# A change to a kernel

A Trainium2 kernel in raw Bass. Each change is traced through the code before it is run; then its result is given, and at the end why.

## The inputs

From the reference program:

~~~python
D_MODEL = 1024
BATCH = 1
SEQ = 1024
DEPTH = 1
CHUNK = 64
D_MIX = D_MODEL
M_HEADS = 4
M_WIDTH = D_MIX // 2
M_HEAD_DIM = M_WIDTH // M_HEADS
CONV_K = 4
A_HEADS = 4
A_WIDTH = D_MIX - M_WIDTH
A_VDIM = A_WIDTH // A_HEADS
A_QKDIM = A_VDIM // 2
D_IN = 4 * M_WIDTH + 2 * M_HEADS + 3 * A_WIDTH
N_BUCKETS = 32
MAX_DISTANCE = 128
Q_BLOCK = 128
N_EXPERTS = 32
TOP_K = 4
D_FF = D_MODEL
SWIGLU_LIMIT = 7.0
SWIGLU_ALPHA = 1.702
EXPERT_BLOCK = 128
EPS = 1e-5
kernel_name = "hybrid_mlstm_diffattn_moe_block"
_drawn_inputs = setup_inputs
def setup_inputs(seed: int = 0) -> dict:
    key = jax.random.key(seed)
    ks = jax.random.split(key, 24)
    f32 = jnp.float32
    nrm = lambda k, s, sc: jax.random.normal(k, s, f32) * sc
    gate_b = jnp.concatenate([
        nrm(ks[5], (DEPTH, M_HEADS), 0.1),
        3.0 + 3.0 * jax.random.uniform(ks[6], (DEPTH, M_HEADS), f32)], axis=-1)
    return {
        "x": jax.random.normal(ks[0], (BATCH, SEQ, D_MODEL), f32),
        "rel_bias": nrm(ks[1], (N_BUCKETS, A_HEADS), 0.5),
        "norm1_g": 1.0 + nrm(ks[2], (DEPTH, D_MODEL), 0.02),
        "w_in": nrm(ks[3], (DEPTH, D_MODEL, D_IN), D_MODEL ** -0.5),
        "conv_w": nrm(ks[4], (DEPTH, CONV_K, 2 * M_WIDTH), CONV_K ** -0.5),
        "conv_b": nrm(ks[7], (DEPTH, 2 * M_WIDTH), 0.01),
        "gate_b": gate_b,
        "mlstm_norm_g": 1.0 + nrm(ks[8], (DEPTH, M_WIDTH), 0.02),
        "lam_q1": nrm(ks[9], (DEPTH, A_QKDIM), 0.1),
        "lam_k1": nrm(ks[10], (DEPTH, A_QKDIM), 0.1),
        "lam_q2": nrm(ks[11], (DEPTH, A_QKDIM), 0.1),
        "lam_k2": nrm(ks[12], (DEPTH, A_QKDIM), 0.1),
        "diff_norm_g": 1.0 + nrm(ks[13], (DEPTH, A_VDIM), 0.02),
        "w_out": nrm(ks[14], (DEPTH, D_MIX, D_MODEL), D_MIX ** -0.5),
        "norm2_g": 1.0 + nrm(ks[15], (DEPTH, D_MODEL), 0.02),
        "router_w": nrm(ks[16], (DEPTH, D_MODEL, N_EXPERTS), D_MODEL ** -0.5),
        "router_b": nrm(ks[17], (DEPTH, N_EXPERTS), 0.01),
        "w_gu": nrm(ks[18], (DEPTH, N_EXPERTS, D_MODEL, 2 * D_FF), D_MODEL ** -0.5),
        "b_gu": nrm(ks[19], (DEPTH, N_EXPERTS, 2 * D_FF), 0.01),
        "w_down": nrm(ks[20], (DEPTH, N_EXPERTS, D_FF, D_MODEL), D_FF ** -0.5),
        "b_down": nrm(ks[21], (DEPTH, N_EXPERTS, D_MODEL), 0.01),
        "final_g": 1.0 + nrm(ks[22], (D_MODEL,), 0.02),
    }
def setup_inputs(seed=0):
    import zlib
    import numpy as np
    out = dict(_drawn_inputs(seed))
    spreads = {}
    factors = {'conv_b': 3.311, 'lam_k1': 4.294, 'b_gu': 8.0, 'b_down': 8.0, 'final_g': 2.824}
    for name, (base, spread) in spreads.items():
        noise = np.random.default_rng([zlib.crc32(name.encode()), seed]).standard_normal(out[name].shape)
        drawn = base * np.exp(spread * noise) if base else spread * noise
        out[name] = __import__('jax').numpy.asarray(drawn.astype(out[name].dtype))
    for name, factor in factors.items():
        out[name] = (out[name] * factor).astype(out[name].dtype)
    return out
~~~

## The kernel

This version passes the check below. Parts that the changes do not touch are left out, as marked.

~~~python
from contextlib import ExitStack
import numpy as np
import concourse.bass as bass
from concourse import mybir
F32 = mybir.dt.float32
F32R = mybir.dt.float32r
I32 = mybir.dt.int32
U32 = mybir.dt.uint32
ACT = mybir.ActivationFunctionType
ALU = mybir.AluOpType
X = mybir.AxisListType.X
P = 128
SEQ = 1024
D_MODEL = 1024
NT = SEQ // P
# ... lines 16 to 18 left out
QKD = 64
CONV_K = 4
N_BUCKETS = 32
MAX_DISTANCE = 128
CHUNK = 64
N_REL = 3 * P - 1
# ... lines 25 to 28 left out
N_EXPERTS = 32
# ... lines 30 to 33 left out
ds = bass.ds
class Steps:
    def __init__(self, sem, per=1, credit=0):
        self.sem, self.per, self.credit = sem, per, credit
    def at(self, turn, k):
        return turn * self.per + (self.credit + k)
# ... lines 40 to 59 left out
def constants():
    f = np.float32
    p = np.arange(P)
    tables = {
# ... lines 64 to 73 left out
        "route_consts": {
            "before": (p[:, None] < p[None, :]).astype(f),
            "upto": (p[:, None] <= p[None, :]).astype(f),
            "unused": np.broadcast_to(np.stack([np.arange(2 * P) + SEQ, np.zeros(2 * P)], axis=1).reshape(1, -1).astype(f), (P, 4 * P)),
            "expert": np.broadcast_to(np.arange(N_EXPERTS, dtype=f), (P, N_EXPERTS)),
            "region": np.broadcast_to(np.arange(N_EXPERTS, dtype=f) * SEQ, (P, N_EXPERTS)),
            "index": np.broadcast_to(np.arange(64, dtype=f), (P, 64)),
            "pick": (p[:, None] % N_EXPERTS == np.arange(N_EXPERTS)[None, :]).astype(f),
# ... lines 82 to 84 left out
    arrays, at = {}, {}
    for table, c in tables.items():
        at[table], n = {}, 0
        for name, v in c.items():
            at[table][name] = (n, n + v.shape[1])
            n += v.shape[1]
        arrays[table] = np.ascontiguousarray(np.concatenate([v.astype(f) for v in c.values()], axis=1))
# ... lines 92 to 117 left out
def norm_and_project(nc, k):
    S = k.steps
# ... lines 120 to 140 left out
    low = S("u_low")
# ... lines 142 to 156 left out
    with ExitStack() as c:
# ... lines 158 to 160 left out
        table = sb("table", [N_BUCKETS, HEADS])
        tabs = sb("tabs", [N_BUCKETS, HEADS, P])
        rows = k.raw_store[2][:, 0:HEADS * N_REL].rearrange("p (h n) -> p h n", n=N_REL)
# ... lines 164 to 177 left out
        uf = [k.raw_store[0][:, p * SEQ:(p + 1) * SEQ].rearrange("p (a b) -> p a b", b=P) for p in range(2)]
        ff, t2, cumf, mm = [xt[0:HEADS, n, :] for n in range(4)]
        packed = k.raw_store[2][:, 0:SEQ]
# ... lines 181 to 195 left out
        def _(sp):
# ... lines 197 to 211 left out
            sp.dma_start(table[:, :], k.d["rel_bias"]).then_inc(tables_loaded, 16)
# ... lines 213 to 221 left out
            sp.dma_start(k.bias_rows.rearrange("h p n -> p h n"), rows[:, :, :]).then_inc(rows_stored, 16)
# ... lines 223 to 243 left out
        def _(pe):
# ... lines 245 to 250 left out
            def product(j):
                g, t, p = ORDER[j]
                past(pe, low, t + 1)
# ... lines 254 to 301 left out
        def _(act):
# ... lines 303 to 310 left out
            def split(t):
                past(act, weighted, t + 1)
                nc.scalar.activation(k.u_high[:, :, t * P:(t + 1) * P], uf[t % 2], ACT.Copy).then_inc(high.sem, 1)
            def split_weights(g, p, q):
# ... lines 315 to 318 left out
                nc.scalar.activation(wh[p][:, at, 0:n], raw[p][:, at, 0:n], ACT.Copy).then_inc(w_high.sem, 1)
            def copy(j):
# ... lines 321 to 323 left out
                if g == 0 and p == 0:
                    past(act, pads, 1)
                    nc.scalar.activation(gp[:, t, :, 0:HEADS], a[:, HALF:HALF + GATES].rearrange("p (a b) -> p a b", b=HEADS), ACT.Copy)
                nc.scalar.activation(k.tok[:, t, g, 2 * p:2 * p + 2, 0:HD], a[:, 0:HALF].rearrange("p (h d) -> p h d", d=HD),
                                     ACT.Copy).then_inc(copied.sem, 1)
# ... lines 329 to 365 left out
            nc.scalar.activation(li, gacc[32:32 + HEADS, :], ACT.Copy).then_inc(g_act.sem, 1)
# ... lines 367 to 379 left out
            nc.scalar.activation(k.wc_h0[:, :, :], k.wc_raw[:, :, :], ACT.Copy).then_inc(k.wc_high.sem, 1)
# ... lines 381 to 383 left out
            nc.scalar.activation(k.a_col[:, :, :], gt[:, :, 0:HEADS], ACT.Copy)
# ... lines 385 to 394 left out
        def _(dve):
# ... lines 396 to 402 left out
            def weight(t):
                past(dve, x_turned, t + 1)
                past(dve, low, t - 1)
                dve.tensor_tensor(uf[t % 2], turned[t % 2][:, :, :], k.g1[:, :, None].broadcast_to([P, KT, P]),
                                  ALU.mult).then_inc(weighted.sem, 1)
            def split(t):
                past(dve, high, t + 1)
                at = slice(t * P, (t + 1) * P)
                dve.tensor_tensor(k.u_low[:, :, at], uf[t % 2], k.u_high[:, :, at], ALU.subtract).then_inc(low.sem, 1)
# ... lines 412 to 415 left out
            def bias_row(h):
                past(dve, row_made, h + 1)
                dve.tensor_copy(rows[:, h, :], pr[:, 0:N_REL]).then_inc(rows_out.sem, 1)
# ... lines 419 to 434 left out
            dve.tensor_copy(tabs[:, :, :], table[:, :, None].broadcast_to([N_BUCKETS, HEADS, P])).then_inc(setup_chain, 1)
# ... lines 436 to 454 left out
            dve.tensor_copy(k.far[:, :], rows[:, :, 0]).then_inc(setup_chain, 1)
# ... lines 456 to 487 left out
            dve.tensor_tensor(pk(32), mprev[:, :, None].broadcast_to([HEADS, NT, P]), mt, ALU.subtract).then_inc(g_dve.sem, 1)
            past(dve, g_dve, step.next())
            dve.tensor_tensor(pk(64), row(t1), mt[:, :, P - 1:P].broadcast_to([HEADS, NT, P]), ALU.subtract).then_inc(g_dve.sem, 1)
# ... lines 491 to 512 left out
def past(eng, steps, n):
    if n > 0:
        eng.wait_ge(steps.sem, n)
# ... lines 516 to 522 left out
    at, n = {}, 0
# ... lines 524 to 531 left out
def heads(nc, k):
    S = k.steps
# ... lines 534 to 568 left out
    with ExitStack() as c:
        sb = lambda n, s, d=F32: c.enter_context(nc.sbuf_tensor(n, s, d))
        two = range(2)
# ... lines 572 to 575 left out
        cx = r2[:, 0:CONV_K - 1 + SEQ]
        qT = [r0[:, 0:SEQ], sb("qT1", [P, SEQ])]
        kT = [r0[:, SEQ:2 * SEQ], sb("kT1", [P, SEQ])]
        ak = [r1[:, 0:SEQ], sb("ak1", [P, SEQ])]
        aq = sb("aq", [P, SEQ])
# ... lines 581 to 584 left out
        oall = [r2[:, SEQ + 4:SEQ + 4 + NT * VW].rearrange("p (t d) -> p t d", d=VW), sb("oall1", [P, NT, VW])]
# ... lines 586 to 588 left out
        pm = [sb(f"pm{m}", [P, SEQ]) for m in two]
# ... lines 590 to 597 left out
        big = c.enter_context(nc.psum_tensor("big", [P, 2, SEQ], F32))
# ... lines 599 to 656 left out
        def _(pe):
# ... lines 658 to 670 left out
            def scores(g):
# ... lines 672 to 676 left out
                for a in range(0, n, 512):
                    cols = slice(a, min(a + 512, n))
                    for m in two:
                        rows = slice(m * QKD, (m + 1) * QKD)
                        last = pe.matmul(big[:, m, cols], aq[rows, at], ak[h % 2][rows, cols], start=True, stop=True)
# ... lines 682 to 753 left out
        def _(act):
            def high(n):
                past(act, w_loaded, 16 * (n + 1))
                past(act, unit_made, 8 * (n // 4) + free_at(n))
                nc.scalar.activation(wh[buffer_of(n // 4, n % 4)][:, :, :], raw[:, :, :], ACT.Copy).then_inc(w_high.sem, 1)
            def out(u):
# ... lines 760 to 770 left out
                nc.scalar.activation(dst, unit_bank(u)[:, :], ACT.Copy).then_inc(unit_out.sem, 1)
# ... lines 772 to 781 left out
            def keys(g):
# ... lines 783 to 786 left out
                nc.scalar.activation(kw[:, :], k_ps, ACT.Copy, scale=k.wk_col[:, t, h:h + 1]).then_inc(kw_ready.sem, 1)
            def copy_quad(g, a, b):
# ... lines 789 to 791 left out
                nc.scalar.activation(pdT[:, a:b, :].rearrange("p n q -> p (n q)"),
                                     turn_ps[:, 0:(b - a) * P], ACT.Copy).then_inc(turned_out.sem, 1)
# ... lines 794 to 802 left out
            def out_num(g):
                h, t = divmod(g, NT)
                past(act, niu, g + 1)
                nc.scalar.activation(oall[h % 2][:, t, 0:HD + 1], n_ps, ACT.Copy).then_inc(n_out.sem, 1)
            def out_values(g):
# ... lines 808 to 813 left out
                nc.scalar.activation(aall[:, t, :], pv_ps, ACT.Copy, scale=r).then_inc(pv_out.sem, 1)
# ... lines 815 to 819 left out
            def copy_mix(h, j, half):
                past(act, turned, turn_at["mix", h, j, half] + 1)
                past(act, mix_stored[half], 16 * (2 * h + 1 - j))
                nc.scalar.activation(mixT[:, half, :], turn_ps[:, :], ACT.Copy,
# ... lines 824 to 875 left out
        def _(dve):
            step = Chain()
            def low(n):
                p = buffer_of(n // 4, n % 4)
                past(dve, w_high, n + 1)
                past(dve, unit_made, 8 * (n // 4) + free_at(n))
                dve.tensor_tensor(wl[p][:, :, :], raw[:, :, :], wh[p][:, :, :], ALU.subtract).then_inc(w_low.sem, 1)
            def conv(h, j, taps):
                w = lambda n: k.conv_w[:, j * HEADS + h, n:n + 1]
                y = (qT, kT)[j][h % 2]
                for n in taps:
                    if n == 0:
                        past(dve, unit_out, 8 * h + (2, 5)[j])
                        ins = dve.tensor_scalar(y[:, :], cx[:, 0:SEQ], w(0), None, ALU.mult)
                    else:
                        ins = dve.scalar_tensor_tensor(out=y[:, :], in0=cx[:, n:n + SEQ], scalar=w(n), in1=y[:, :],
# ... lines 892 to 910 left out
            def maxima(g):
# ... lines 912 to 916 left out
                dve.tensor_tensor(b, b, k.near[:, h, None, 2 * P - near:].broadcast_to([P, 2, near]), ALU.add).then_inc(chain, 1)
# ... lines 918 to 921 left out
            def states(g):
# ... lines 923 to 925 left out
                if t == 0:
                    dve.tensor_copy(cst[:, 0:HD + 1], u_ps).then_inc(state.sem, 1)
                    dve.sem_inc(o_ready.sem, 1)
# ... lines 929 to 969 left out
            def tail_scale(h, j):
                if j:
# ... lines 972 to 976 left out
                    dve.tensor_tensor(a, a, hrs[:, 1, :, None].broadcast_to([P, NT, HD]), ALU.mult).then_inc(mixed.sem, 1)
                    dve.tensor_tensor(den[:, :, 0], den[:, :, 0], hrs[:, 0, :], ALU.mult).then_inc(chain, 1)
                    dve.wait_ge(chain, step.next())
                else:
                    o = oall[h % 2][:, :, 0:HD]
                    dve.tensor_tensor(o, o, den[:, :, :].broadcast_to([P, NT, HD]), ALU.mult).then_inc(mixed.sem, 1)
# ... lines 983 to 989 left out
            def early(h, t):
# ... lines 991 to 993 left out
                elif n < TILES:
                    low(n)
# ... lines 996 to 1004 left out
            def late(h, t):
# ... lines 1006 to 1008 left out
                if t == 0 and h > 0 and n < TILES:
                    low(n)
# ... lines 1011 to 1014 left out
            low(1)
            arg_e(0, 0)
            low(2)
            conv(0, 0, range(CONV_K))
            low(3)
            conv(0, 1, range(CONV_K))
            low(4)
# ... lines 1022 to 1034 left out
class Kit:
    def __init__(self, nc, ctx, d, const_at):
        self.nc, self.ctx, self.d, self.const_at = nc, ctx, d, const_at
        self.passed = self.sem("waits_passed")
    def sb(self, name, shape, dt=F32):
        return self.ctx.enter_context(self.nc.sbuf_tensor(name, shape, dt))
    def name_consts(self, table, tile):
        for name, (a, b) in self.const_at[table].items():
# ... lines 1043 to 1045 left out
    def steps(self, name, per=1, credit=0):
        return Steps(self.sem(name), per, credit)
def front(nc, k):
    k.mix_dram = nc.dram_tensor("mix_dram", (2 * HEADS, P, SEQ), F32, kind="Internal").ap()
    k.m_dram = nc.dram_tensor("m_dram", (HEADS, SEQ), F32, kind="Internal").ap()
    setup(nc, k)
    with ExitStack() as c:
        sb = lambda n, s, d=F32: c.enter_context(nc.sbuf_tensor(n, s, d))
        k.u_high = sb("u_high", [P, KT, SEQ], F32R)
        k.u_low = sb("u_low", [P, KT, SEQ], F32R)
# ... lines 1056 to 1063 left out
        k.wc_raw = r1[:, SEQ:2 * SEQ].rearrange("p (a b) -> p a b", b=P)
        k.wo_loaded = k.steps("wo_prefetched", 16)
        k.wo_raw = [r[:, half * SEQ:half * SEQ + D_MODEL] for r in k.raw_store for half in range(2)]
        k.wc_h0 = sb("wc_h0", [P, KT, P], F32R)
        k.wc_l0 = sb("wc_l0", [P, KT, P], F32R)
        k.wc_loaded, k.wc_high, k.wc_low = k.steps("wc_loaded", 16), k.steps("wc_high"), k.steps("wc_low")
# ... lines 1070 to 1072 left out
HALF_ROWS = P // 2
SPARE = 2 * P
MOST = SEQ // P
CH = 12
# ... lines 1077 to 1083 left out
def mix_and_route(nc, k):
    S = k.steps
# ... lines 1086 to 1113 left out
    earlier = S("earlier", 2)
# ... lines 1115 to 1121 left out
    items = k.sem("items_chain")
# ... lines 1123 to 1125 left out
    with ExitStack() as c:
# ... lines 1127 to 1129 left out
        b_raw = [k.raw[4 + n // 2][0:2 * N_EXPERTS, 2 * (n % 2):2 * (n % 2) + 2, :].rearrange("p a b -> p (a b)") for n in range(3)]
        b_hi = k.raw[5][0:2 * N_EXPERTS, 2:4, :].rearrange("p a b -> p (a b)").bitcast(F32R)
# ... lines 1132 to 1134 left out
        rw = sb("rw", [P, KT, N_EXPERTS])
        rb = sb("rb", [P, N_EXPERTS])
        blank = sb("blank", [P, 4 * P], I32)
        two = range(2)
# ... lines 1139 to 1146 left out
        lg = sb("lg", [P, N_EXPERTS])
        t8 = sb("t8", [P, 8])
        i8 = sb("i8", [P, 8], U32)
# ... lines 1150 to 1153 left out
        oh = sb("oh", [P, TOP_K, N_EXPERTS])
        ohb = sb("ohb", [P, TOP_K, N_EXPERTS])
        mask = sb("mask", [P, N_EXPERTS])
        macc = sb("macc", [P, N_EXPERTS])
        base = sb("base", [P, 1, N_EXPERTS])
# ... lines 1159 to 1162 left out
        it = sb("it", [N_EXPERTS, 16])
        iv = sb("iv", [N_EXPERTS, 3 * ITEMS + 1])
        iw = sb("iw", [N_EXPERTS, 3 * ITEMS])
# ... lines 1166 to 1170 left out
        E = N_EXPERTS
# ... lines 1172 to 1181 left out
        def _(sp):
            for p in range(2):
                sp.sem_inc(stored[p].sem, stored[p].credit)
            def load_mix(i, p):
                sp.dma_start(mx[p][:, :, :], k.mix_dram[:, :, ds((2 * i + p) * P, P)].rearrange("k p n -> p k n")
                             ).then_inc(loaded[p].sem, 16)
            def load_x(i, p):
                sp.dma_start(ht[p][:, :], x_tiles[ds(2 * i + p, 1)].rearrange("o p d -> (o p) d")).then_inc(x_loaded[p].sem, 16)
# ... lines 1190 to 1199 left out
            for q in range(2):
                for n in range(3):
                    sp.dma_start(b_raw[n][q * N_EXPERTS:(q + 1) * N_EXPERTS, :],
                                 k.d["b_experts"].rearrange("e g n -> e (g n)")[:, n * 1024:(n + 1) * 1024]).then_inc(b_loaded.sem, 16)
            sp.wait_ge(blanks.sem, blanks.at(0, 2))
            sp.dma_start(k.slot_table[0:N_EXPERTS * SEQ].rearrange("(p n) o -> p (n o)", p=P), blank[:, :]).then_inc(blank_stored.sem, 16)
            sp.dma_start(k.slot_table[N_EXPERTS * SEQ:].rearrange("(p n) o -> p (n o)", p=16), blank[0:16, 0:8]).then_inc(blank_stored.sem, 16)
            for n in range(SPARE // P):
                for rows in (k.h_dram, k.u2_dram):
                    sp.dma_start(rows[SEQ + n * P:SEQ + (n + 1) * P, :], zrow[:, :]).then_inc(rows_stored.sem, 16)
            def pair(i):
                for p in two:
# ... lines 1212 to 1215 left out
                    at = ds((2 * i + p) * P, P)
# ... lines 1217 to 1233 left out
        def _(act):
            act.sem_inc(m_high.sem, m_high.credit)
            act.sem_inc(u_copied.sem, u_copied.credit)
            def high(i, p):
                act.wait_ge(gated.sem, gated.at(i, p + 1))
                act.wait_ge(o_made.sem, o_made.at(i, p - 1))
                nc.scalar.activation(mh[p][:, :, :], mx[p][:, :, :], ACT.Copy).then_inc(m_high.sem, 1)
# ... lines 1241 to 1250 left out
            def pair(i):
                for p in two:
# ... lines 1253 to 1258 left out
                    nc.scalar.activation(uT[:, :, :], t_ps[:, :, :], ACT.Copy).then_inc(u_copied.sem, 1)
# ... lines 1260 to 1265 left out
            for n in range(KT):
                if n == len(k.wo_raw):
                    past(act, w_loaded, 16 * (KT - n))
                nc.scalar.activation(wh[:, n, :], raw(n), ACT.Copy).then_inc(w_high.sem, 1)
# ... lines 1270 to 1273 left out
        def _(pe):
            pe.sem_inc(logits.sem, logits.credit)
            pe.sem_inc(o_made.sem, o_made.credit)
            pe.sem_inc(u_turned.sem, u_turned.credit)
# ... lines 1278 to 1329 left out
        def _(dve):
            dve.sem_inc(top.sem, top.credit)
            dve.sem_inc(rstd_ready.sem, rstd_ready.credit)
            step = Chain(PER)
            dve.sem_inc(m_low.sem, m_low.credit)
            dve.sem_inc(h_ready.sem, h_ready.credit)
# ... lines 1336 to 1341 left out
            def open_gates(i, p):
                dve.wait_ge(loaded[p].sem, loaded[p].at(i, 16))
                at = ds((2 * i + p) * P, P)
                dve.tensor_tensor(mx[p][:, 0:HEADS, :], mx[p][:, 0:HEADS, :], k.o_gate[:, :, at],
                                  ALU.mult).then_inc(gated.sem, 1)
            def low(i, p):
                dve.wait_ge(m_high.sem, m_high.at(i, p + 1))
                dve.tensor_tensor(ml[p][:, :, :], mx[p][:, :, :], mh[p][:, :, :], ALU.subtract).then_inc(m_low.sem, 1)
            def slots(i, p, b):
# ... lines 1351 to 1354 left out
                dve.tensor_tensor(ohb[:, :, :], oh[:, :, :], base[:, :, :].broadcast_to([P, TOP_K, E]), ALU.mult).then_inc(chain, 1)
# ... lines 1356 to 1370 left out
            def pair(i):
                step.turn(i)
                for p in two:
# ... lines 1374 to 1377 left out
                    if not is_last(i):
                        low(i + 1, p)
# ... lines 1380 to 1384 left out
                    dve.sem_inc(k.passed, 1)
# ... lines 1386 to 1410 left out
                dve.sem_inc(chain, step.left())
            open_gates(0, 0)
            low(0, 0)
# ... lines 1414 to 1417 left out
            low(0, 1)
# ... lines 1419 to 1458 left out
            dve.tensor_scalar(it[:, 5:6], k.c["self"][0:E, :], float(SEQ), None, ALU.mult).then_inc(items, 1)
# ... lines 1460 to 1477 left out
        def _(pool):
            pool.sem_inc(pairs_sent.sem, pairs_sent.credit)
            pool.memset(k.bias[2 * N_EXPERTS:, :].bitcast(F32), 0.0)
            pool.wait_ge(b_loaded.sem, b_loaded.at(0, 96))
            hi, lo = slice(0, N_EXPERTS), slice(N_EXPERTS, 2 * N_EXPERTS)
# ... lines 1483 to 1488 left out
                pool.tensor_tensor(k.bias[lo, n * 1024:(n + 1) * 1024], b_raw[n][lo, :], b_hi[lo, :],
                                   ALU.subtract).then_inc(b_parts.sem, 1)
            pool.wait_ge(b_parts.sem, b_parts.at(0, 3))
            pool.wait_ge(blank_stored.sem, blank_stored.at(0, 32))
            with pool.Fori(0, NT // 2) as i:
                for p in two:
                    pool.wait_ge(slot_ready.sem, slot_ready.at(i, p + 1))
                    pool.sem_inc(k.passed, 1)
                    for n in range(TOP_K):
                        pool.indirect_dma_start(
                            out=k.slot_table, out_offset=bass.IndirectOffsetOnAxis(ap=si[p][:, n:n + 1].bitcast(U32), axis=0),
                            in_=pair_of[p][:, n, :], in_offset=None).then_inc(scattered[p].sem, 16)
                    pool.wait_ge(scattered[p].sem, scattered[p].at(i, 64))
                    pool.sem_inc(pairs_sent.sem, 1)
            first_rows(nc, k, pool, m_low, stored, rows_stored)
ITEM_STEPS = 19
# ... lines 1505 to 1524 stand in the diff
    raw_loaded = k.raw_loaded
    h_split = S("w_high_split", CH)
    l_split = S("w_low_split", CH - len(POOL_CHUNKS), credit=5)
    l_split_pool = S("w_low_split_pool", len(POOL_CHUNKS), credit=2)
    parts_used = S("parts_used", CH, credit=1)
    idx_loaded, xg_loaded = k.idx_loaded, k.xg_loaded
    pairs_kept = S("next_pairs_kept", 1, credit=2)
    x_turned = S("xg_turned", 2, credit=1)
    x_high = S("xg_high", 2, credit=1)
    x_low = S("xg_low", 2, credit=1)
    sel_ready = S("expert_picked", 1)
    gu_read = S("gate_up_read", 4)
    folded = S("second_high_copied", 6)
    y_read = S("y_read", 2, credit=2)
    gate_ready = S("gate_clamped", 4)
    sig_ready = S("sigmoid_ready", 4)
    up_ready = S("second_up_clamped", 4)
    act_ready = S("act_ready", 4, credit=1)
    act_turned = S("act_turned", 4, credit=2)
    a_high = S("act_high", 4)
    a_low = S("act_low", 4, credit=1)
    y_stored = S("y_stored", 32)
    rows_added = S("rows_added", 1)
    mine_ready = S("mine_ready", 1)
    with ExitStack() as c:
        sb = lambda n, s, d=F32: c.enter_context(nc.sbuf_tensor(n, s, d))
        ps = lambda n, s: c.enter_context(nc.psum_tensor(n, s, F32))
        bias, raw = k.bias, k.raw
        wh = [sb(f"wh{s}", [P, 4, 512], F32R) for s in range(HIGHS)]
        wl = [sb(f"wl{s}", [P, 4, 512], F32R) for s in range(LOWS)]
        table = k.pairs
        ahead = sb("pairs_next", [P, 2, 2], I32)
        mine = sb("pairs_mine", [P, 2, 2], I32)
        xg = k.xg
        xh, xl = sb("xh", [P, KT, P], F32R), sb("xl", [P, KT, P], F32R)
        ah, al = sb("ah", [P, KT, P], F32R), sb("al", [P, KT, P], F32R)
        xb = sb("xb", [P, KT, P], F32R)
        ab = sb("ab", [P, KT, P], F32R)
        sel = sb("sel", [P, 2, P], F32R)
        tg = sb("tg", [P, 2, 256])
        uc = sb("uc", [P, 2, 256])
        hh = sb("hh", [H, 512])
        av = [sb(f"av{s}", [P, 2, 256]) for s in range(2)]
        y = sb("y", [P, 2, D_MODEL])
# ... lines 1569 to 1572 left out
        count = lambda eng: eng.value_load(k.items[0:1, 3 * ITEMS:3 * ITEMS + 1], min_val=1, max_val=ITEMS - 2)
        gate = lambda rows, b: mine[rows, b, 1:2].bitcast(F32)
        def low_done(i, ch):
            turns, own = divmod(ch, CH)
            on_pool = own in POOL_CHUNKS
            steps = l_split_pool if on_pool else l_split
            before = sum((c in POOL_CHUNKS) == on_pool for c in range(own + 1))
            return steps.sem, steps.at(i, turns * steps.per + before)
        @block.sync
        def _(sp):
            def chunk(i, e, ch):
                sp.wait_ge(*low_done(i, ch - RAW))
                sp.dma_start(raw[ch % RAW][:, :, :], k.d["w_experts"][ds(e, 1), ch % CH].rearrange("o p k n -> (o p) k n")
                             ).then_inc(raw_loaded[ch % RAW].sem, 16)
            items = count(sp)
            with sp.Fori(0, items) as i:
                e = sp.value_load(k.items[0:1, ds(i, 1)], min_val=0, max_val=N_EXPERTS - 1)
                for ch in range(RAW, CH):
                    chunk(i, e, ch)
                e = sp.value_load(k.items[0:1, ds(i + 1, 1)], min_val=0, max_val=N_EXPERTS - 1)
                for ch in range(CH, CH + RAW):
                    chunk(i, e, ch)
            for s in range(RAW):
                sp.wait_ge(raw_loaded[s].sem, raw_loaded[s].at(items, 16))
            sp.sem_inc(k.passed, 1)
# ... lines 1598 to 1609 stand in the diff
            pool.tensor_tensor(wl[ch % LOWS][:, :, :], raw[ch % RAW][:, :, :], wh[ch % HIGHS][:, :, :],
                               ALU.subtract).then_inc(l_split_pool.sem, 1)
        @block.gpsimd
        def _(pool):
# ... lines 1614 to 1647 stand in the diff
                def add(b, rows, n):
                    pool.indirect_dma_start(
                        out=k.h_dram, out_offset=bass.IndirectOffsetOnAxis(ap=mine[rows, b, 0:1].bitcast(U32), axis=0),
                        in_=y[rows, b, :], in_offset=None, compute_op=ALU.add).then_inc(y_stored.sem, n)
                with pool.If(both > 0):
                    add(0, slice(0, P), 16)
                    add(1, slice(0, H), 16)
                with pool.Else():
# ... lines 1656 to 1664 stand in the diff
                both = eng.value_load(k.items[0:1, ds(i + 2 * ITEMS, 1)], min_val=0, max_val=1)
                with eng.If(both > 0):
                    body(i, 2)
                with eng.Else():
                    body(i, 1)
        @block.tensor
        def _(pe):
            pe.sem_inc(parts_used.sem, parts_used.credit)
            def turn(b):
                for n in range(KT):
                    last = pe.transpose(x_ps[:, n, :], xg[b][:, n * P:(n + 1) * P], k.c["ident"])
                last.then_inc(x_turned.sem, 1)
            def turn_next(i):
                pe.wait_ge(xg_loaded.sem, xg_loaded.at(i, 64))
                turn(0)
            def turn_act(i, g, blocks):
                pe.wait_ge(act_ready.sem, act_ready.at(i, g + 1))
# ... lines 1682 to 1686 left out
            def biases(i, g, blocks):
# ... lines 1688 to 1691 left out
                for b in range(blocks):
                    pe.matmul(acc[g % 2][b][:, :], sel[:, b, :], bias[:, g * 512:(g + 1) * 512], start=True, stop=False)
# ... lines 1694 to 1707 left out
            def second_block(ch):
# ... lines 1709 to 1712 left out
                for kk in range(4):
                    n = half * 4 + kk
                    pe.matmul(out[0:H, :], both[:, n, H:], w_lo[:, kk, :], start=False, stop=False)
                    last = pe.matmul(out[:, :], both[:, n, :], w_hi[:, kk, :], start=False, stop=half == 1 and kk == 3)
                return last
            def products(i, ch, blocks):
# ... lines 1719 to 1723 left out
                last.then_inc(parts_used.sem, 1)
            def item(i, blocks):
# ... lines 1726 to 1728 left out
                else:
                    pe.sem_inc(x_turned.sem, 1)
                pe.wait_ge(sel_ready.sem, sel_ready.at(i, 1))
                if blocks == 2:
# ... lines 1733 to 1736 left out
                    for ch in range(2):
                        second_block(ch).then_inc(parts_used.sem, 1)
# ... lines 1739 to 1741 left out
                        turn_act(i, (ch - 3) // 2, blocks)
                pe.wait_ge(a_low.sem, a_low.at(i, 2))
                products(i, 8, blocks)
                turn_next(i)
                products(i, 9, blocks)
                turn_act(i, 3, blocks)
                products(i, 10, blocks)
                products(i, 11, blocks)
            pe.sem_inc(act_turned.sem, act_turned.credit)
            pe.wait_ge(pairs_kept.sem, pairs_kept.at(0, 0))
            pe.wait_ge(xg_loaded.sem, xg_loaded.at(0, 32))
            turn(0)
            per_item(pe, item)
        @block.scalar
        def _(act):
            def high(i, ch):
                act.wait_ge(raw_loaded[ch % RAW].sem, raw_loaded[ch % RAW].at(i, 16 * (ch // RAW + 1)))
# ... lines 1759 to 1764 stand in the diff
                return nc.scalar.activation(xb[:, :, H:], x_ps[:, :, 0:H], ACT.Copy)
            def high_next(i):
                act.wait_ge(x_turned.sem, x_turned.at(i, 2))
                copy_x(0).then_inc(x_high.sem, 1)
            def high_second(i):
                act.wait_ge(x_turned.sem, x_turned.at(i, 1))
                copy_x(1).then_inc(x_high.sem, 1)
            def fold_high(i, g):
                act.wait_ge(parts_used.sem, parts_used.at(i, LAST_CHUNK[g] + 1))
                if g == 0:
                    act.wait_ge(y_read.sem, y_read.at(i, 0))
                else:
                    act.wait_ge(gate_ready.sem, gate_ready.at(i, g))
                    act.wait_ge(up_ready.sem, up_ready.at(i, g))
                nc.scalar.activation(hh[:, :], acc[g % 2][1][H:, :], ACT.Copy).then_inc(folded.sem, 1)
            def silu(i, g, blocks):
                act.wait_ge(gate_ready.sem, gate_ready.at(i, g + 1))
                nc.scalar.activation(tg[:, 0:blocks, :], tg[:, 0:blocks, :], ACT.Silu,
                                     scale=ALPHA).then_inc(sig_ready.sem, 1)
            def high_act(i, g, blocks):
                act.wait_ge(act_turned.sem, act_turned.at(i, g + 1))
                if g == 0:
                    act.wait_ge(parts_used.sem, parts_used.at(i, 0))
                last = nc.scalar.activation(ah[:, 2 * g:2 * g + 2, :], a_ps[:, 0, :, :], ACT.Copy, scale=1.0 / ALPHA)
                if blocks == 2:
                    last = nc.scalar.activation(ab[:, 2 * g:2 * g + 2, H:], a_ps[:, 1, :, 0:H], ACT.Copy,
                                                scale=1.0 / ALPHA)
                last.then_inc(a_high.sem, 1)
            def out(i, half, blocks):
                act.wait_ge(parts_used.sem, parts_used.at(i, LAST_CHUNK[4 + half] + 1))
                act.wait_ge(rows_added.sem, rows_added.at(i, 1))
                act.wait_ge(mine_ready.sem, mine_ready.at(i, 1))
                first = nc.scalar.activation(y[:, 0, half * 512:half * 512 + 512], acc[half][0][:, :], ACT.Copy,
                                             scale=gate(slice(0, P), 0))
                if blocks == 1:
                    first.then_inc(y_read.sem, 1)
                else:
                    if half == 0:
                        act.wait_ge(gate_ready.sem, gate_ready.at(i, 4))
                        act.wait_ge(up_ready.sem, up_ready.at(i, 4))
                    else:
                        act.wait_ge(y_read.sem, y_read.at(i, 1))
                    nc.scalar.activation(hh[:, :], acc[half][1][H:, :], ACT.Copy,
                                         scale=gate(slice(H, P), 1)).then_inc(folded.sem, 1)
            def item(i, blocks):
                if blocks == 2:
                    high_second(i)
                high(i, HIGHS - 1)
                for g in range(4):
                    high(i, 2 * g + HIGHS)
                    if blocks == 2:
                        fold_high(i, g)
                    silu(i, g, blocks)
                    if g == 0 and blocks == 1:
                        act.sem_inc(x_high.sem, 1)
                    high(i, 2 * g + HIGHS + 1)
                    if g < 3:
# ... lines 1822 to 1827 stand in the diff
                high(i, CH + 4)
                out(i, 1, blocks)
                if blocks == 1:
# ... lines 1831 to 1836 stand in the diff
            copy_x(0).then_inc(x_high.sem, 1)
            for ch in range(1, HIGHS - 1):
                high(0, ch)
            per_item(act, item)
        @block.vector
        def _(dve):
            dve.sem_inc(act_ready.sem, act_ready.credit)
            dve.sem_inc(a_low.sem, a_low.credit)
            dve.memset(xg[1][H:, :], 0.0).then_inc(pairs_kept.sem, 1)
            dve.memset(tg[H:, 1, :], 0.0)
            dve.memset(uc[H:, 1, :], 0.0)
            def low(i, ch):
                if ch % CH in POOL_CHUNKS:
                    return
                dve.wait_ge(h_split.sem, h_split.at(i, ch + 1))
                if ch >= LOWS - 1:
                    dve.wait_ge(parts_used.sem, parts_used.at(i, ch - LOWS + 1))
                dve.tensor_tensor(wl[ch % LOWS][:, :, :], raw[ch % RAW][:, :, :], wh[ch % HIGHS][:, :, :],
                                  ALU.subtract).then_inc(l_split.sem, 1)
            def rest_x(b):
                if b == 0:
                    return dve.tensor_tensor(xl[:, :, :], x_ps[:, :, :], xh[:, :, :], ALU.subtract)
                return dve.tensor_tensor(xb[:, :, 0:H], x_ps[:, :, 0:H], xb[:, :, H:], ALU.subtract)
# ... lines 1860 to 1864 left out
                rest_x(1).then_inc(x_low.sem, 1)
            def swiglu(i, g, blocks):
                dve.wait_ge(parts_used.sem, parts_used.at(i, LAST_CHUNK[g] + 1))
                first, second = acc[g % 2]
                gate_1 = dve.tensor_scalar(tg[:, 0, :], first[:, 0:256], LIMIT, None, ALU.min)
                if blocks == 1:
                    gate_1.then_inc(gate_ready.sem, 1)
                up_1 = dve.tensor_scalar(uc[:, 0, :], first[:, 256:512], LIMIT, -LIMIT, ALU.min, ALU.max)
                if blocks == 1:
                    up_1.then_inc(gu_read.sem, 1)
                    dve.sem_inc(up_ready.sem, 1)
                else:
                    dve.wait_ge(folded.sem, folded.at(i, g + 1))
                    dve.tensor_tensor(hh[:, :], second[0:H, :], hh[:, :], ALU.add).then_inc(gu_read.sem, 1)
                    dve.wait_ge(gu_read.sem, gu_read.at(i, g + 1))
                    dve.tensor_scalar(tg[0:H, 1, :], hh[:, 0:256], LIMIT, None, ALU.min).then_inc(gate_ready.sem, 1)
# ... lines 1881 to 1886 stand in the diff
                                         in1=tg[:, 0:blocks, :], op0=ALU.add, op1=ALU.mult).then_inc(act_ready.sem, 1)
            def low_act(i, g, blocks):
                dve.wait_ge(a_high.sem, a_high.at(i, g + 1))
                at = slice(2 * g, 2 * g + 2)
                last = dve.scalar_tensor_tensor(out=al[:, at, :], in0=a_ps[:, 0, :, :], scalar=1.0 / ALPHA,
                                                in1=ah[:, at, :], op0=ALU.mult, op1=ALU.subtract)
                if blocks == 2:
                    last = dve.scalar_tensor_tensor(out=ab[:, at, 0:H], in0=a_ps[:, 1, :, 0:H], scalar=1.0 / ALPHA,
                                                    in1=ab[:, at, H:], op0=ALU.mult, op1=ALU.subtract)
                last.then_inc(a_low.sem, 1)
            def out_second(i, half):
                dve.wait_ge(folded.sem, folded.at(i, 5 + half))
                dve.scalar_tensor_tensor(out=y[0:H, 1, half * 512:half * 512 + 512], in0=acc[half][1][0:H, :],
                                         scalar=gate(slice(0, H), 1), in1=hh[:, :],
                                         op0=ALU.mult, op1=ALU.add).then_inc(y_read.sem, 1)
            def item(i, blocks):
                if blocks == 2:
# ... lines 1904 to 1910 stand in the diff
                    low(i, 2 * g + 5)
                    if g < 3:
                        low_act(i, g, blocks)
                low_next(i)
                low_act(i, 3, blocks)
                low(i, CH)
                low(i, CH + 1)
                if blocks == 2:
                    out_second(i, 0)
                low(i, CH + 2)
                if blocks == 2:
                    out_second(i, 1)
            dve.sem_inc(l_split.sem, l_split.credit)
            low(0, 0)
            dve.wait_ge(x_high.sem, x_high.at(0, 0))
            rest_x(0).then_inc(x_low.sem, 1)
            for ch in range(1, LOWS - 1):
                low(0, ch)
            per_item(dve, item)
def final_norm(nc, k, out):
    S = k.steps
# ... lines 1932 to 1970 left out
                dve.reciprocal(rstd[:, at], rms[:, at]).then_inc(rstd_ready.sem, 1)
                dve.wait_ge(rstd_ready.sem, rstd_ready.at(1, g + 1))
                for t in (2 * g, 2 * g + 1):
                    dve.scalar_tensor_tensor(out=ot[:, t, :], in0=ht[:, t, :], scalar=rstd[:, t:t + 1], in1=fg[:, :],
                                             op0=ALU.mult, op1=ALU.mult).then_inc(normed.sem, 1)
def back(nc, k, out):
    k.h_dram = nc.dram_tensor("h_dram", (SEQ + SPARE, D_MODEL), F32, kind="Internal").ap()
    k.u2_dram = nc.dram_tensor("u2_dram", (SEQ + SPARE, D_MODEL), F32, kind="Internal").ap()
    k.slot_table = nc.dram_tensor("slot_table", (N_EXPERTS * SEQ + HALF_ROWS, 2), I32, kind="Internal").ap()
    k.items = k.sb("items", [1, 3 * ITEMS + 1], I32)
    with ExitStack() as c:
        k.route_cons = c.enter_context(nc.sbuf_tensor("route_cons", [P, k.d["route_consts"].shape[1]], F32))
        k.name_consts("route_consts", k.route_cons)
        k.raw = [r[:, 0:4 * 512].rearrange("p (a b) -> p a b", b=512) for r in k.raw_store]
        k.raw += [c.enter_context(nc.sbuf_tensor(f"raw{s}", [P, 4, 512], F32)) for s in range(len(k.raw), RAW)]
        k.bias = c.enter_context(nc.sbuf_tensor("bias", [P, 6 * 512], F32R))
# ... lines 1987 to 1993 stand in the diff
        k.o_gate_scope.close()
        experts(nc, k)
    final_norm(nc, k, out)
def lay_out(inputs):
    x = {n: np.asarray(a) for n, a in inputs.items()}
    ca = np.ascontiguousarray
    mw = HEADS * HD
    w_in = x["w_in"][0]
    c0, c1 = 4 * mw, 4 * mw + 2 * HEADS
    feature_tiles = lambda w: w.reshape(KT, P, -1).transpose(1, 0, 2)
    starts = [0, mw, c1, c1 + mw]
    chan = np.stack([feature_tiles(w_in[:, s + h * HD:s + (h + 1) * HD]) for h in range(HEADS) for s in starts]
                    + [feature_tiles(w_in[:, 3 * mw + h * HD:3 * mw + (h + 1) * HD]) for h in range(HEADS)])
    tok = [w_in[:, s + n:s + n + mw // 2] for s in (2 * mw, c1 + 2 * mw) for n in (0, mw // 2)]
    tok_gates = feature_tiles(np.concatenate([tok[0], w_in[:, c0 + HEADS:c1], w_in[:, c0:c0 + HEADS]], axis=1))
    tok = np.stack([feature_tiles(w) for w in tok[1:]])
    consts, _ = constants()
    half = lambda w: w.reshape(N_EXPERTS, 2, KT // 2, P, -1).transpose(1, 0, 3, 2, 4)
    gu, dn = x["w_gu"][0], x["w_down"][0]
    groups = [np.concatenate([gu[:, :, g * 256:(g + 1) * 256], gu[:, :, D_FF + g * 256:D_FF + (g + 1) * 256]], axis=2)
# ... lines 2014 to 2016 left out
    experts = np.stack([halves[g][s] for g, s in order], axis=1)
    bg, bd = x["b_gu"][0], x["b_down"][0]
    biases = np.stack([np.concatenate([bg[:, g * 256:(g + 1) * 256], bg[:, D_FF + g * 256:D_FF + (g + 1) * 256]], axis=1)
                       for g in range(4)] + [bd[:, g * 512:(g + 1) * 512] for g in range(2)], axis=1)
# ... lines 2021 to 2034 left out
def build(nc, d, out):
    with ExitStack() as ctx:
        k = Kit(nc, ctx, d, constants()[1])
        k.raw_store = [ctx.enter_context(nc.sbuf_tensor(f"raw{s}", [P, w], F32, side="right"))
                       for s, w in enumerate((4 * 512, 4 * 512, 4 * 512 + 32))]
        k.o_gate_scope = ctx.enter_context(ExitStack())
        k.o_gate = k.o_gate_scope.enter_context(nc.sbuf_tensor("o_gate", [P, HEADS, SEQ], F32, side="right"))
        front(nc, k)
        back(nc, k, out)
def kernel(**inputs):
# ... lines 2045 to 2051 left out
    out = nc.dram_tensor("out_0", (SEQ, D_MODEL), F32, kind="ExternalOutput")
    build(nc, d, out.ap())
    r = _run(nc, [arrays], core_ids=[0])
    return r.results[0]["out_0"].reshape(1, SEQ, D_MODEL)
~~~

## The check

Each version is built for the chip and then run in the instruction-level simulator with its race detector on. The run must end, and the outputs must be finite and agree with the reference within bounds. A version can fail by a data race, a semaphore race, a deadlock, NaN or inf, wrong values, a read of memory that it has not written, or a refusal by the build. The simulator fills memory that was never written with NaN and refuses most reads of bytes that still belong to an earlier tile.

## Change 1, to the kernel above

~~~diff
--- before.py
+++ after.py
@@ -1505,20 +1505,20 @@
 def first_rows(nc, k, pool, m_low, stored, rows_stored):
     H = HALF_ROWS
     pool.dma_start(k.pairs[:, 0, :], k.slot_table[0:P, :]).then_inc(k.idx_loaded.sem, 16)
-    for q in range(2):
-        pool.dma_start(k.pairs[q * H:(q + 1) * H, 1, :], k.slot_table[P:P + H, :]).then_inc(k.idx_loaded.sem, 16)
+    pool.dma_start(k.pairs[0:H, 1, :], k.slot_table[P:P + H, :]).then_inc(k.idx_loaded.sem, 16)
     for p in range(2):
         pool.wait_ge(stored[p].sem, stored[p].at(NT // 2, 0))
     pool.wait_ge(rows_stored.sem, rows_stored.at(4, 0))
     pool.wait_ge(m_low.sem, m_low.at(NT // 2, 0))
-    pool.wait_ge(k.idx_loaded.sem, k.idx_loaded.at(0, 48))
+    pool.wait_ge(k.idx_loaded.sem, k.idx_loaded.at(0, 32))
     pool.sem_inc(k.passed, 1)
     gather_rows(k, pool)
 def gather_rows(k, pool):
     for b, rows in ((0, slice(0, P)), (1, slice(0, HALF_ROWS))):
         pool.indirect_dma_start(
             out=k.xg[b][rows, :], out_offset=None, in_=k.u2_dram,
-            in_offset=bass.IndirectOffsetOnAxis(ap=k.pairs[rows, b, 0:1].bitcast(U32), axis=0)).then_inc(k.xg_loaded.sem, 16)
+            in_offset=bass.IndirectOffsetOnAxis(ap=k.pairs[rows, b, 0:1].bitcast(U32), axis=0),
+            bounds_check=SEQ - 1, oob_is_err=False).then_inc(k.xg_loaded.sem, 16)
 def experts(nc, k):
     S = k.steps
     H = HALF_ROWS
@@ -1598,12 +1598,7 @@
         def fetch(pool, n):
             slot = pool.value_load(k.items[0:1, ds(n + ITEMS, 1)], min_val=0, max_val=N_EXPERTS * SEQ - P)
             pool.dma_start(table[:, 0, :], k.slot_table[ds(slot, P), :]).then_inc(idx_loaded.sem, 16)
-            for q in range(2):
-                pool.dma_start(table[q * H:(q + 1) * H, 1, :], k.slot_table[ds(slot + P, H), :]).then_inc(idx_loaded.sem, 16)
-        def pick(pool, n):
-            e = pool.value_load(k.items[0:1, ds(n, 1)], min_val=0, max_val=N_EXPERTS - 1)
-            pool.tensor_copy(sel[:, 0, :], k.c["pick"][:, ds(e, 1)].broadcast_to([P, P]))
-            pool.tensor_copy(sel[:, 1, 0:H], k.c["pick"][:, ds(e, 1)].broadcast_to([P, H])).then_inc(sel_ready.sem, 1)
+            pool.dma_start(table[0:H, 1, :], k.slot_table[ds(slot + P, H), :]).then_inc(idx_loaded.sem, 16)
         def pool_low(pool, i, ch):
             pool.wait_ge(h_split.sem, h_split.at(i, ch + 1))
             pool.wait_ge(parts_used.sem, parts_used.at(i, ch - LOWS + 1))
@@ -1614,34 +1609,35 @@
             pool.sem_inc(l_split_pool.sem, l_split_pool.credit)
             pool.dma_start(mine[:, 0, :], k.slot_table[0:P, :]).then_inc(y_stored.sem, 32)
             pool.memset(sel[:, 1, H:].bitcast(F32), 0.0).then_inc(pairs_kept.sem, 1)
-            pick(pool, 0)
             pool.wait_ge(pairs_kept.sem, pairs_kept.at(0, 0))
             pool.wait_ge(xg_loaded.sem, xg_loaded.at(0, 32))
-            pool.tensor_copy(ahead[:, :, :], table[:, :, :]).then_inc(pairs_kept.sem, 1)
+            pool.tensor_copy(ahead[:, 0, :], table[:, 0, :])
+            pool.tensor_copy(ahead[0:H, 1, :], table[0:H, 1, :]).then_inc(pairs_kept.sem, 1)
             pool.wait_ge(pairs_kept.sem, pairs_kept.at(0, 1))
             pool.sem_inc(k.passed, 1)
             fetch(pool, 1)
             with pool.Fori(0, count(pool)) as i:
                 pool.wait_ge(x_turned.sem, x_turned.at(i, 1))
-                pool.wait_ge(idx_loaded.sem, idx_loaded.at(i, 96))
+                pool.wait_ge(idx_loaded.sem, idx_loaded.at(i, 64))
                 pool.sem_inc(k.passed, 1)
                 gather_rows(k, pool)
                 pool.wait_ge(y_stored.sem, y_stored.at(i, 32))
                 pool.sem_inc(rows_added.sem, 1)
                 pool.wait_ge(pairs_kept.sem, pairs_kept.at(i, 1))
                 pool.sem_inc(k.passed, 1)
-                pool.tensor_copy(mine[:, :, :], ahead[:, :, :]).then_inc(mine_ready.sem, 1)
+                pool.tensor_copy(mine[H:, 1, :], ahead[0:H, 1, :])
+                pool.tensor_copy(mine[:, 0, :], ahead[:, 0, :])
+                pool.tensor_copy(mine[0:H, 1, :], ahead[0:H, 1, :]).then_inc(mine_ready.sem, 1)
                 pool.wait_ge(mine_ready.sem, mine_ready.at(i, 1))
                 pool.wait_ge(xg_loaded.sem, xg_loaded.at(i, 64))
                 pool.sem_inc(k.passed, 1)
-                pool.tensor_copy(ahead[:, :, :], table[:, :, :]).then_inc(pairs_kept.sem, 1)
+                pool.tensor_copy(ahead[:, 0, :], table[:, 0, :])
+                pool.tensor_copy(ahead[0:H, 1, :], table[0:H, 1, :]).then_inc(pairs_kept.sem, 1)
                 pool.wait_ge(pairs_kept.sem, pairs_kept.at(i, 2))
                 pool.sem_inc(k.passed, 1)
                 fetch(pool, i + 2)
                 pool.wait_ge(act_ready.sem, act_ready.at(i, 4))
                 pool_low(pool, i, 11)
-                pool.wait_ge(parts_used.sem, parts_used.at(i, 10))
-                pick(pool, i + 1)
                 both = pool.value_load(k.items[0:1, ds(i + 2 * ITEMS, 1)], min_val=0, max_val=1)
                 pool.wait_ge(y_read.sem, y_read.at(i, 2))
                 pool.sem_inc(k.passed, 1)
@@ -1656,9 +1652,8 @@
                     add(0, slice(0, P), 32)
             items = count(pool)
             pool.wait_ge(xg_loaded.sem, xg_loaded.at(items, 32))
-            pool.wait_ge(idx_loaded.sem, idx_loaded.at(items, 96))
+            pool.wait_ge(idx_loaded.sem, idx_loaded.at(items, 64))
             pool.wait_ge(y_stored.sem, y_stored.at(items, 32))
-            pool.wait_ge(sel_ready.sem, sel_ready.at(items, 1))
             pool.sem_inc(k.passed, 1)
         def per_item(eng, body):
             with eng.Fori(0, count(eng)) as i:
@@ -1759,6 +1754,10 @@
                 if ch >= HIGHS - 1:
                     act.wait_ge(parts_used.sem, parts_used.at(i, ch - HIGHS + 1))
                 nc.scalar.activation(wh[ch % HIGHS][:, :, :], raw[ch % RAW][:, :, :], ACT.Copy).then_inc(h_split.sem, 1)
+            def pick(n):
+                e = act.value_load(k.items[0:1, ds(n, 1)], min_val=0, max_val=N_EXPERTS - 1)
+                nc.scalar.activation(sel[:, :, :].rearrange("p a b -> p (a b)")[:, 0:P + H],
+                                     k.c["pick"][:, ds(e, 1)].broadcast_to([P, P + H]), ACT.Copy).then_inc(sel_ready.sem, 1)
             def copy_x(b):
                 if b == 0:
                     return nc.scalar.activation(xh[:, :, :], x_ps[:, :, :], ACT.Copy)
@@ -1822,6 +1821,8 @@
                         high_act(i, g, blocks)
                 high_next(i)
                 high_act(i, 3, blocks)
+                act.wait_ge(parts_used.sem, parts_used.at(i, 10))
+                pick(i + 1)
                 high(i, CH + 2)
                 high(i, CH + 3)
                 out(i, 0, blocks)
@@ -1831,6 +1832,7 @@
                     act.wait_ge(y_read.sem, y_read.at(i, 2))
                     act.sem_inc(folded.sem, folded.per)
             nc.scalar.preload_act_table(ACT.Silu)
+            pick(0)
             act.sem_inc(y_read.sem, y_read.credit)
             high(0, 0)
             act.wait_ge(x_turned.sem, x_turned.at(0, 0))
@@ -1881,6 +1883,8 @@
                     dve.tensor_scalar(uc[0:H, 1, :], hh[:, 256:512], LIMIT, -LIMIT, ALU.min, ALU.max).then_inc(up_ready.sem, 1)
                     dve.wait_ge(up_ready.sem, up_ready.at(i, g + 1))
                 dve.wait_ge(gu_read.sem, gu_read.at(i, g + 1))
+                if g == 3:
+                    low(i, 2 * g + 4)
                 dve.wait_ge(sig_ready.sem, sig_ready.at(i, g + 1))
                 dve.wait_ge(act_turned.sem, act_turned.at(i, g - 1))
                 dve.scalar_tensor_tensor(out=av[g % 2][:, 0:blocks, :], in0=uc[:, 0:blocks, :], scalar=1.0,
@@ -1904,7 +1908,8 @@
                     low_second(i)
                 low(i, 3)
                 for g in range(4):
-                    low(i, 2 * g + 4)
+                    if g < 3:
+                        low(i, 2 * g + 4)
                     swiglu(i, g, blocks)
                     if g == 0 and blocks == 1:
                         dve.sem_inc(x_low.sem, 1)
@@ -1987,7 +1992,7 @@
         k.mx = [c.enter_context(nc.sbuf_tensor(f"mx{p}", [P, KT, P], F32)) for p in range(2)]
         k.xg = [m[:, :, :].rearrange("p a b -> p (a b)") for m in k.mx]
         k.pairs = c.enter_context(nc.sbuf_tensor("pairs", [P, 2, 2], I32))
-        k.idx_loaded = k.steps("idx_loaded", 48)
+        k.idx_loaded = k.steps("idx_loaded", 32)
         k.xg_loaded = k.steps("xg_loaded", 32)
         k.raw_loaded = [k.steps(f"raw_loaded{s}", 16 * CH // RAW) for s in range(RAW)]
         mix_and_route(nc, k)
~~~

### Trace

1. The hunks.
- `first_rows`: block 1 of `k.pairs` is loaded into partitions 0:64 only, two DMAs, wait 32.
- `gather_rows`: adds `bounds_check=SEQ - 1, oob_is_err=False`.
- `fetch`: two DMAs; the pool `pick` is removed.
- Pool body: `ahead` copies split in two; `mine` filled by three copies, one across partitions; `idx_loaded` waits 96 to 64; the `parts_used` wait, `pick` and the final `sel_ready` wait are removed.
- ScalarE: new `pick`, one activation into `sel`; `pick(0)` in the prologue, `pick(i + 1)` behind a `parts_used` wait.
- VectorE: `low(i, 10)` moves inside `swiglu` for g == 3.
- `idx_loaded` per-turn step 48 to 32.

2. Counts on `idx_loaded`. `first_rows` adds 32 and waits `at(0, 32)` = 32. `fetch(pool, 1)` brings 64; turn 0 waits 64. `fetch(pool, 2)` brings 96; turn 1 waits 32 + 64 = 96. After the last turn the total is 32·(items + 2), and the wait is items·32 + 64, equal. Each fetch follows the wait on the previous total, so each value is met only by the full pair.

3. Unwritten bytes in the tables. `table[H:, 1, :]` and `ahead[H:, 1, :]` are no longer written. Readers: `gather_rows` reads block 1 at `slice(0, HALF_ROWS)`, the `ahead` copies read `table[0:H, 1, :]`, the `mine` copies read `ahead[0:H, 1, :]`. `gate(slice(H, P), 1)` reads `mine[H:, 1]`, written by the new first copy. Every read byte has a writer.

4. Ordering of the pool copies. The Trainium skill, "GPSIMD Engine Reference", states that consecutive Pool instructions are no barrier between cores, so each pair is checked. `mine[H:, 1, :] <- ahead[0:H, 1, :]` reads what the previous `ahead` copy wrote, and `pool.wait_ge(pairs_kept.sem, pairs_kept.at(i, 1))` stands before it: value 3 in turn 0, reached by the two memsets and the second `ahead` copy. The three `mine` copies write disjoint bytes. Only the last of each group increments. The same page gives the queue as FIFO per core and completion as a join of all eight cores, so the increment on the last copy follows each core's share of the earlier ones. The later overwrite of `ahead` sits behind `mine_ready.at(i, 1)`. Earlier ScalarE and VectorE readers of `mine` are covered by `y_read.at(i - 1, 2)` and `y_stored.at(i, 32)`. The copy starts at partition 0 and writes from partition 64, both quadrant starts; whether the builder accepts it on GpSimd the Trainium skill does not say.

5. The bounds check. Blank slots hold `np.arange(2 * P) + SEQ`, that is 1024 to 1279. Before, these gathered the zero rows of `u2_dram`. With the bound at 1023 they are skipped, so those rows of `xg` keep old contents. Are the old contents written and finite? `k.xg` is a view of `k.mx`, the same tensor, fully loaded by `load_mix` and gated in the routing phase; later it holds earlier gathered rows. No unwritten byte is read by `pe.transpose`. A stale token row passes through the products independently of other tokens; the result is scaled by `gate`, 0 for a blank slot, and finite times 0 is 0. The add lands in `h_dram` rows 1024 and above, the spare rows. Output rows are untouched. The `xg_loaded` increments stay 16 per DMA as written; how skipped descriptors count is not printed, and the DMA page has all 16 engines post on the software path.

6. Shape of the new `pick`. `sel` is [128, 2, 128], flattened to 256 columns; columns 0:192 are `sel[:, 0, :]` and `sel[:, 1, 0:64]`, exactly what the two pool copies wrote. The pool memset covers `sel[:, 1, H:]`, columns 192:256, disjoint. The output dtype is F32R from ScalarE, like `wh` and `xh`. The source is an SBUF column at a register offset with step 0; values 0 and 1 copy exactly. `ds(i + 1, 1)` reaches index `items` ≤ ITEMS − 2, inside the range.

7. Ordering on `sel`. The write of `pick(i + 1)` waits for `parts_used.at(i, 10)` = 12i + 11. With credit 1, chunk ch gives 12i + ch + 2, so this is chunk 9 of item i. The `biases` calls are left out; this is the wait the pool held, unchanged in value. Readers wait `sel_ready.at(i, 1)` = i + 1: `pick(0)` gives 1, `pick(1)` gives 2. Increment i + 2 comes after chunk 9, which follows TensorE's wait for i + 1 in its own order. The last increment, to items + 1, now has no waiter; it is a compute instruction on ScalarE followed by `out(i, 1)`, and no DMA is left in flight by it.

8. Can the new ScalarE wait deadlock? It follows `high_act(i, 3, blocks)`, which waits `act_turned.at(i, 4)` = 4i + 6, the increment of `turn_act(i, 3, blocks)` given credit 2. TensorE issues that after `products(i, 9, blocks)`. The wait is therefore already met when reached. The next item's TensorE wait on `sel_ready` needs only this point of ScalarE's item i.

9. The pool's dropped `parts_used.at(i, 10)`. Following pool work is the `add` of `y`, behind `y_read.at(i, 2)`, which comes after the last chunk. That is a stronger wait.

10. The moved `low(i, 10)`. It now comes after the clamps of group 3, later in VectorE's order. Its waits: `h_split.at(i, 11)`, that is `high(i, 10)`, and `parts_used.at(i, 11 − LOWS)`, which formerly was met even before `swiglu(i, 3)`. Does anything swiglu(3) awaits need `low(10)`? It waits for chunk `LAST_CHUNK[3]` and `folded.at(i, 4)`. The prologue's `range(1, LOWS - 1)` and `low(i, 3)` give LOWS = 4, with `low(i, CH + 2)` last. ScalarE's `high(i, ch)` waits for `raw_loaded`; the sync queue issues chunk ch after `low_done(i, ch - RAW)`. Chunk 10's low gates chunk 10 + RAW, with RAW at least 6 from `k.raw[5]`, so chunk 16 or later. `high(i, CH + 4)` = chunk 16 fixes HIGHS − 2 = 4, HIGHS = 6, and before `fold_high(i, 3)` and `silu(i, 3)` ScalarE reaches only `high(i, 12)`. Those need lows up to 6. TensorE needs `wl` of chunk 10 only at `products(i, 10)`, after `turn_act(i, 3)`. No cycle.

11. Order of `l_split` increments. Between `low(i, 9)` and `low(i, 11)` the only low is still 10, so `low_done` counts hold. Its neighbours touch `tg`, `uc`, `hh` and `av`, none shared with `wl`, `raw` or `wh`; `sig_ready` still precedes the read of `tg`.

12. Weighing. Counts agree, no read lacks a writer, no cycle appears. The riskiest new access is `mine[H:, 1, :]`, written by a copy with no increment of its own and read by ScalarE; it is closed by `act.wait_ge(mine_ready.sem, mine_ready.at(i, 1))` on the last copy of the group. Residual risks are a detector that does not extend that increment to the first two copies, and a build refusal of the cross-partition copy or the dynamic broadcast. The forecast is a pass.

Verdict before the run: it passes the check (chance of passing: 66 in 100).

### Result

The version failed with a data race.

~~~text
RaceCondition: Serialization hazard (Pool instruction with Q7 core 0 writing SBUF partitions 64-79 then Pool instruction with Q7 core 4 writing SBUF partitions 64-79): the earlier instruction is Pool instruction #84 and engine Pool is only synchronized with Pool instructions through #79 when the current instruction issues; two Q7 cores both reading, or both writing, the same 16 SBUF partitions at the same time can corrupt data and hang the Pool engine (seen on trn2 hardware). Make the Pool engine wait for the earlier instruction's completion before it issues the current one.
Earlier instruction:
I-7200 :  PL TensorCopy out=[dt.int32@pairs_mine_set+258:[[4, 64], [1, 2]]] in=[dt.int32@pairs_next_set+2:[[4, 64], [1, 2]]] 
Current instruction:
I-7201 :  PL TensorCopy out=[dt.int32@pairs_mine_set:[[4, 128], [1, 2]]] in=[dt.int32@pairs_next_set:[[4, 128], [1, 2]]] 
~~~

## Trying a fix

The message names two Pool copies into `mine`. I-7200, instruction #84, is `mine[H:, 1, :]` from `ahead[0:H, 1, :]`. Cores count from the operand's start partition, 64, so core 0 writes 64-79. I-7201 is `mine[:, 0, :]`; starting at partition 0, its core 4 writes 64-79. Nothing waits between them, so Pool is synchronized only through #79. The added cross-partition copy set this off; step 4 checked disjoint bytes and missed shared partitions. One repair is to have I-7200's completion awaited before I-7201. Reordering alone cannot help, as both copies write partitions 64-127. `mine_ready` gets a second step per turn, and ScalarE waits for both. The `ahead` copies start at partition 0 and follow the final `mine_ready` wait, so they need no mending.

~~~diff
--- before.py
+++ after.py
@@ -1546,5 +1546,5 @@
     y_stored = S("y_stored", 32)
     rows_added = S("rows_added", 1)
-    mine_ready = S("mine_ready", 1)
+    mine_ready = S("mine_ready", 2)
     with ExitStack() as c:
         sb = lambda n, s, d=F32: c.enter_context(nc.sbuf_tensor(n, s, d))
@@ -1626,8 +1626,10 @@
                 pool.wait_ge(pairs_kept.sem, pairs_kept.at(i, 1))
                 pool.sem_inc(k.passed, 1)
-                pool.tensor_copy(mine[H:, 1, :], ahead[0:H, 1, :])
+                pool.tensor_copy(mine[H:, 1, :], ahead[0:H, 1, :]).then_inc(mine_ready.sem, 1)
+                pool.wait_ge(mine_ready.sem, mine_ready.at(i, 1))
+                pool.sem_inc(k.passed, 1)
                 pool.tensor_copy(mine[:, 0, :], ahead[:, 0, :])
                 pool.tensor_copy(mine[0:H, 1, :], ahead[0:H, 1, :]).then_inc(mine_ready.sem, 1)
-                pool.wait_ge(mine_ready.sem, mine_ready.at(i, 1))
+                pool.wait_ge(mine_ready.sem, mine_ready.at(i, 2))
                 pool.wait_ge(xg_loaded.sem, xg_loaded.at(i, 64))
                 pool.sem_inc(k.passed, 1)
@@ -1793,5 +1795,5 @@
                 act.wait_ge(parts_used.sem, parts_used.at(i, LAST_CHUNK[4 + half] + 1))
                 act.wait_ge(rows_added.sem, rows_added.at(i, 1))
-                act.wait_ge(mine_ready.sem, mine_ready.at(i, 1))
+                act.wait_ge(mine_ready.sem, mine_ready.at(i, 2))
                 first = nc.scalar.activation(y[:, 0, half * 512:half * 512 + 512], acc[half][0][:, :], ACT.Copy,
                                              scale=gate(slice(0, P), 0))
~~~

In turn i Pool waits for 2i + 1 after the cross-partition copy and 2i + 2 after the last copy, so cores 0 and 4 never write partitions 64-79 together. ScalarE also waits for 2i + 2. The next turn's copy is ordered after `pool_low` through `y_read`, likely by TensorE's left-out wait on chunk 11. Remaining risks are a left-out user of `mine_ready` and a fault of the other hunks that stayed hidden. A pass is likely. Chance of passing: 83 in 100.

The patched version passed the check.

The run confirms that one counted wait between the copies clears the hazard; the patched version was not run on a chip. The fault is cured. The forecast's order through TensorE rests on left-out lines. "follow the final `mine_ready` wait" is false of the two `ahead` copies before the loop: the `pairs_kept.at(i, 1)` wait orders those before the `mine` copies.

## Why change 1 failed

The deciding rule comes from the message: two Q7 cores that both write, or both read, the same 16 SBUF partitions need a completion wait between their instructions, even where the bytes differ. Before the change, the one copy `mine[:, :, :]` from `ahead[:, :, :]` started at partition 0, so each core kept its own partitions. The message reports corruption and hangs seen on trn2; this kernel was not run on a chip.

The trace in hindsight. Step 4 visited the pair and closed it with "The three `mine` copies write disjoint bytes." It assumed that byte overlap is the only conflict between Pool instructions. Its FIFO argument shows only that the last increment follows each core's share of the earlier copies; it does not keep the shares of different cores apart. It noted that the copy "starts at partition 0 and writes from partition 64", then asked only whether the builder accepts it. Asking which core serves which partitions in each copy, next to the no-barrier warning already cited, would have exposed the unordered pair. Step 12 picked the right copy but tested it against the ScalarE reader instead of its Pool neighbour. The counts of steps 2, 7 and 8 hold.

To carry over. When a change adds a GpSimd compute instruction or moves the start partition of one of its operands, list which Q7 core reads and which writes each 16 SBUF partitions, in it and in the GpSimd compute instructions that no completion wait separates from it. Where two different cores both read, or both write, the same 16 partitions, the later instruction needs a wait that covers the completion of the earlier one, or an explicit drain between them, even if the bytes are disjoint.
